# A change to a kernel

A Trainium2 kernel in Tile. Each change is traced through the code before it is run; then its result is given, and at the end why.

## The inputs

From the reference program:

~~~python
D_MODEL = 1024
BATCH = 1
SEQ = 256
DEPTH = 2
GRID_W = 64
HEAD_DIM = 64
A_Q_HEADS = 8
A_KV_HEADS = 2
A_GROUP = A_Q_HEADS // A_KV_HEADS
B_HEADS = 4
B_V_DIM = 2 * HEAD_DIM
A_WIDTH = A_Q_HEADS * HEAD_DIM
B_WIDTH = B_HEADS * B_V_DIM
A_Q_COLS = A_Q_HEADS * HEAD_DIM
A_KV_COLS = A_KV_HEADS * HEAD_DIM
B_QK_COLS = 2 * B_HEADS * HEAD_DIM
B_V_COLS = B_HEADS * B_V_DIM
IN_COLS = A_Q_COLS + 2 * A_KV_COLS + 2 * B_QK_COLS + B_V_COLS
N_BRANCH = 2
D_FF = 2816
Q_BLOCK = 128
ROPE_THETA = 10000.0
ROPE_AXIS_DIM = HEAD_DIM // 2
N_ADA = 9
EPS = 1e-6
CTX_LEN = 256
MIX_HALF = D_MODEL // 2
RET_HEADS = 4
RET_DV = MIX_HALF // RET_HEADS
RET_DK = RET_DV // 2
RET_DECAY_BASE = 5
GLA_HEADS = 4
GLA_DV = MIX_HALF // GLA_HEADS
GLA_DK = GLA_DV // 2
GLA_GATE_RANK = 16
GLA_GATE_TAU = 16.0
SCAN_CHUNK = 64
RET_QK = RET_HEADS * RET_DK
RET_V = RET_HEADS * RET_DV
GLA_QK = GLA_HEADS * GLA_DK
GLA_V = GLA_HEADS * GLA_DV
ATT_HEAD_DIM = 64
ATT_Q_HEADS = D_MODEL // ATT_HEAD_DIM
def setup_inputs(seed=0):
    out = dict(first_inputs(seed))
    for name, value in second_inputs(seed + 1).items():
        if name != "x":
            out[name + "_2"] = value
    return out
def setup_inputs(seed=0):
    import zlib
    import numpy as np
    out = dict(_drawn_inputs(seed))
    spreads = {}
    factors = {'ada_b': 4.479,
     'norm_g': 7.278,
     'qk_g': 8.0,
     'lam_p': 8.0,
     'subln_g': 8.0,
     'b_gate': 24.742,
     'final_g': 2.777,
     'ev_gla_gk_b_2': 8.0,
     'ev_gla_norm_g_2': 91.068,
     'od_sink_2': 34.157,
     'ev_ret_theta_2': 6.468}
    for name, (base, spread) in spreads.items():
        noise = np.random.default_rng([zlib.crc32(name.encode()), seed]).standard_normal(out[name].shape)
        drawn = base * np.exp(spread * noise) if base else spread * noise
        out[name] = __import__('jax').numpy.asarray(drawn.astype(out[name].dtype))
    for name, factor in factors.items():
        out[name] = (out[name] * factor).astype(out[name].dtype)
    return out
~~~

## The kernel

This version passes the check below. Parts that the changes do not touch are left out, as marked.

~~~python
import math
from contextlib import ExitStack, contextmanager
import numpy as np
import concourse.bass as bass
import concourse.tile as tile
from concourse import mybir
from concourse._compat import with_exitstack
F32 = mybir.dt.float32
F32R = mybir.dt.float32r
BF16 = mybir.dt.bfloat16
I32 = mybir.dt.int32
AF = mybir.ActivationFunctionType
# ... lines 13 to 15 left out
DRAM = bass.MemoryType.DRAM
P = 128
T = 256
D = 1024
KT = D // P
FF = 2816
# ... lines 22 to 28 stand in the diff
    inv = (f(1.0) / (f(10000.0) ** (np.arange(0, 32, 2, dtype=f) / f(32)))).astype(f)
    def rope(row, col):
        c = np.zeros((T, 64), f)
        s = np.zeros((T, 64), f)
        for sec, pos in enumerate((row, col)):
# ... lines 34 to 39 left out
    def tiles(a):
# ... lines 41 to 45 left out
    s_, t_ = t[:, None], t[None, :]
# ... lines 47 to 77 left out
class Stream:
    def __init__(self, name, nraw, nw, ps_t, ps_n):
        self.name = name
        self.nraw = nraw
        self.nw = nw
        self.ps_t = ps_t
# ... lines 84 to 115 stand in the diff
    load(ident, A["k_f"][:, 0:128])
    identb = tl([P, P], BF16, "identb")
    nc.vector.tensor_copy(identb, ident)
    def const(c0, n, tag):
        t = pl([P, n], F32, tag)
        load(t, A["k_f"][:, c0 : c0 + n])
# ... lines 122 to 131 left out
    nc.gpsimd.memset(ones, 1.0)
    mhalf = tl([P, 16], F32, "mhalf")
    nc.gpsimd.memset(mhalf, -0.5)
    cc = tl([P, 24], F32, "cc")
    load(cc, A["cvec"])
# ... lines 137 to 194 stand in the diff
    def bg(n):
        for _ in range(min(n, len(queue))):
            queue.pop(0)()
    def need(*keys):
        while any(k not in scratch for k in keys):
            queue.pop(0)()
# ... lines 201 to 217 stand in the diff
        nc.scalar.copy(h, src)
        nc.vector.tensor_sub(l, src, h)
        return h, l
    def wload(S, ap, a, b):
        r = tl([P, D], F32, "rawx", X.nraw)
# ... lines 223 to 226 left out
        hv = h[:, : a * b].rearrange("p (a b) -> p a b", a=a)
        lv = l[:, : a * b].rearrange("p (a b) -> p a b", a=a)
# ... lines 229 to 234 left out
        mm(o, lhsT=lh, rhs=rh, start=first, stop=False)
        mm(o, lhsT=lh, rhs=rl, start=False, stop=False)
        mm(o, lhsT=ll, rhs=rh, start=False, stop=last)
    def proj_T(S, nT, W, c0, ps, nk=KT, n=256):
        tr_product(ps, nT, [wcols(S, W, k0, 4, c0, n) for k0 in range(0, nk, 4)], nk, n)
    def tr_product(ps, nT, ws, nk=KT, n=256):
        for b in range(n // P):
            o = ps[:, b * T : b * T + T]
            c = slice(b * P, b * P + P)
            for k in range(nk):
                wh, wl = ws[k // 4]
                nh, nl = nT(k)
                mm3(o, wh[:, k % 4, c], wl[:, k % 4, c], nh, nl, k == 0, k == nk - 1)
    def nat_product(o, nT, ws, t):
        tt = slice(t * P, t * P + P)
        for k in range(KT):
            wh, wl = ws[k // 4]
            nh, nl = nT(k)
            mm3(o, nh[:, tt], nl[:, tt], wh[:, k % 4, :], wl[:, k % 4, :], k == 0, k == KT - 1)
    def proj_N(S, nT, W, c0, outs):
        ws = [wcols(S, W, k0, 4, c0, 256) for k0 in (0, 4)]
        for t in range(2):
            nat_product(outs[t], nT, ws, t)
# ... lines 258 to 274 stand in the diff
        nc.scalar.activation(junk, x, AF.Square, accum_out=ss)
# ... lines 276 to 282 stand in the diff
                c = slice(kg * 512, kg * 512 + 512)
                n = b2()
                if rms:
                    nc.vector.scalar_tensor_tensor(n, xs[t][:, c], r, G[:, c], ALU.mult, ALU.mult)
                else:
# ... lines 288 to 294 stand in the diff
                c = slice(j * 512, j * 512 + 512)
                x = xs[t][:, c]
                tmp = b2()
                nc.vector.tensor_mul(tmp, accs[t][j], gate[:, c])
                if alpha is None:
# ... lines 300 to 303 left out
    def hidden_split(src, scale=None):
        hh, hl = b2(dt=F32R), b2(dt=F32R)
        if scale is None:
            nc.scalar.copy(hh, src)
            nc.vector.tensor_sub(hl, src, hh)
        else:
# ... lines 310 to 317 stand in the diff
            return tiles[k // 2][0][:, c], tiles[k // 2][1][:, c]
        return f
    def down(S, accs, hT, Wd, k0, nk, first, last):
        for k in range(nk):
            wh, wl = wload(S, Wd[(k0 + k) * P : (k0 + k + 1) * P, :].unsqueeze(1), 1, D)
            for t in range(2):
                tt = slice(t * P, t * P + P)
                for j in range(2):
                    c = slice(j * 512, j * 512 + 512)
                    hh, hl = hT(k)
                    mm3(accs[t][j], hh[:, tt], hl[:, tt], wh[:, 0, c], wl[:, 0, c], first and k == 0, last and k == nk - 1)
    def ffn(S, nT, wg, wu, wd, nbg):
        accs = [[bank("acc") for _ in range(2)] for _ in range(2)]
        NP = FF // 256
        for p in range(NP):
            pg = bank("gu")
            proj_T(S, nT, wg, p * 256, pg)
            pu = bank("gu")
            proj_T(S, nT, wu, p * 256, pu)
# ... lines 337 to 349 stand in the diff
        return ap.unsqueeze(2).broadcast_to([P, n, m])
    def bh(ap, n):
        return ap.unsqueeze(1).broadcast_to([P, n, ap.shape[-1]])
    def rope(src, nh, cos, sin, dst3, view):
# ... lines 354 to 359 left out
        for a, b in ((0, 16), (16, 0)):
            sv = sin3[:, :, a : a + 16].unsqueeze(1).broadcast_to([P, nh, 2, 16])
            nc.vector.tensor_mul(d4[:, :, :, a : a + 16], s4[:, :, :, b : b + 16], sv)
        nc.vector.tensor_add(dst3, view(t1), view(t2))
    def mixing(S, l, nT):
# ... lines 365 to 468 left out
        for i, sc in ((0, 0.125), (1, None)):
# ... lines 470 to 483 left out
        for t in range(2):
# ... lines 485 to 515 left out
            for b in range(2):
                pv = pt[:, b * 256 : b * 256 + 256].rearrange("p (b t) -> p b t", b=2)
                hv, lv = [a.rearrange("p (b t) -> p b t", b=2)[:, :, tt] for a in od[b]]
# ... lines 519 to 561 left out
    def layer_norm(S, xs, g, b):
        for t in range(2):
            x = xs[t]
            st = tl([P, 2, 6], F32, "bnst" + S.name, 2)
# ... lines 566 to 573 left out
    def mlp(S, nT, w1, w2):
        accs = [[bank("acc") for _ in range(2)] for _ in range(2)]
        NP = FF2 // 256
        for p in range(NP):
            ps = bank("gu")
            proj_T(S, nT, w1, p * 256, ps)
            hd = b2()
            nc.scalar.activation(hd, ps, AF.Relu)
            nc.scalar.activation(hd, hd, AF.Square)
            down(S, accs, kpairs([hidden_split(hd)]), w2, 2 * p, 2, p == 0, p == NP - 1)
            bg(2)
        return accs
    keep = {}
# ... lines 587 to 593 stand in the diff
        nc.vector.tensor_mul(yy, yy, xx)
        nc.vector.tensor_mul(y2, yy, yy)
        nc.vector.memset(acc, 1.0 / 19)
        for i in range(8, -1, -1):
            nc.vector.tensor_mul(acc, acc, y2)
            nc.vector.tensor_scalar_add(acc, acc, 1.0 / (2 * i + 1))
# ... lines 600 to 606 stand in the diff
        W = A["ev_w_in_2"][0]
        own = n == "c"
        def pr_T(c0):
            ps = bank(S.ps_t)
            proj_T(S, nT, W, c0, ps)
# ... lines 612 to 620 left out
        lgam = keep["lgam"]
# ... lines 622 to 628 left out
        def states(kd, v, tag):
            ps = bank("mi")
            for dr in range(2):
                for p in range(2):
# ... lines 633 to 638 left out
                    c = slice((2 * dr + p) * P, (2 * dr + p) * P + P)
                    for e in range(2):
                        h = 2 * p + e
                        for t in range(2):
                            mm(
# ... lines 644 to 656 stand in the diff
            for b in range(2):
                pg = pr_T(c0 + b * 256)
                g = b2()
                nc.scalar.activation(g, pg, AF.Tanh, scale=0.5)
                nc.vector.scalar_tensor_tensor(g, g, 1.0, pg, ALU.add, ALU.mult)
# ... lines 662 to 668 left out
        with phase_pool("ret" + n):
# ... lines 670 to 685 left out
            if own:
                for dr, ramp in enumerate((ramp_dn, ramp_up)):
                    o = b2()
                    nc.vector.scalar_tensor_tensor(
                        o.rearrange("p (a t) -> p a t", a=2), ka.rearrange("p (a t) -> p a t", a=2), 0.125,
                        powers(ramp, dr, False), ALU.mult, ALU.mult,
                    )
                    kd.append(o)
# ... lines 694 to 700 stand in the diff
                nc.vector.tensor_scalar_mul(d, pn[0], lgam[:, h : h + 1])
                nc.vector.scalar_tensor_tensor(d, pn[1], lgam[:, 4 + h : 5 + h], d, ALU.mult, ALU.add)
                nc.scalar.activation(d, d, AF.Exp)
                r = slice(64 * (h % 2), 64 * (h % 2) + 64)
# ... lines 705 to 714 left out
            for t in range(2):
                pso = bank(S.ps_n)
                for h in range(4):
# ... lines 718 to 724 left out
                    if not own:
                        for dr in range(2):
                            q = (h // 2) * T + t * P
                            mm(o, lhsT=qd[dr][:, q : q + P], rhs=S0[:, dr, h, :], start=False, stop=dr == 1)
# ... lines 729 to 738 stand in the diff
            nc.gpsimd.memset(gkw, 0.0)
            for dr in range(2):
                load(gkw[96 + 16 * dr : 112 + 16 * dr, dr * 256 : dr * 256 + 256], A["ev_gla_gk_w_2"][0, dr])
            gkb = rows_bcast(A["ev_gla_gk_b_2"][0].rearrange("a d -> (a d)"), 512, "gkb")
            ng = pl([P, 1], F32, "glang")
# ... lines 744 to 747 left out
            for k in range(KT):
                nh, nl = nT(k)
# ... lines 750 to 764 left out
            qb = b2()
            nc.scalar.mul(qb, pq, 0.125)
            pk = pr_T(1792)
            kb = b2()
            nc.scalar.copy(kb, pk)
# ... lines 770 to 776 stand in the diff
                tabs = []
                for dr in range(2):
                    E = pl([P, 2, 4, P], F32, "E4", 1)
                    Ei = pl([P, 2, P], F32, "Ei", 1)
# ... lines 781 to 787 stand in the diff
                        nc.scalar.activation(E[:, t, :, :], ps.rearrange("p (m t) -> p m t", m=4), AF.Exp, scale=1.0 / 16)
                        nc.scalar.activation(Ei[:, t, :], ps[:, 0:P], AF.Exp, scale=-1.0 / 16)
                    qdec, kinv, qx, kx = [pl([P, 2, P], F32, nm, 2) for nm in ("qdec", "kinv", "qx", "kx")]
                    kend = pl([P, 2, 64], F32, "kend", 2)
                    cs = slice(64 * dr, 64 * dr + 64)
# ... lines 793 to 798 left out
                    tot = [E[:, t, 2, 127:128] if dr == 0 else E[:, t, 2, 0:1] for t in range(2)]
                    q0 = None
                    if not own:
                        q0 = pl([P, P], F32, "q0", 2)
# ... lines 803 to 808 left out
                for e in range(2):
# ... lines 810 to 812 left out
                    for dr in range(2):
                        qdec, kinv, kend, qx, kx, q0 = tabs[dr]
# ... lines 815 to 823 left out
                    for dr in range(2):
                        qdec, kinv, kend, qx, kx, q0 = tabs[dr]
# ... lines 826 to 828 left out
                    for t in range(2):
# ... lines 830 to 836 left out
                        if not own:
                            for dr in range(2):
                                qdec, kinv, kend, qx, kx, q0 = tabs[dr]
# ... lines 840 to 845 left out
    def window():
# ... lines 847 to 855 left out
        ps = bank("mi")
# ... lines 857 to 861 left out
        ps = bank("mi")
# ... lines 863 to 867 left out
        ps = bank("gu")
# ... lines 869 to 880 left out
        for half in range(2):
# ... lines 882 to 885 left out
            for t in range(2):
# ... lines 887 to 896 left out
                for b in range(2):
                    pv = pt[:, b * 256 : b * 256 + 256].rearrange("p (b t) -> p b t", b=2)
# ... lines 899 to 902 left out
            for e in range(2):
# ... lines 904 to 906 left out
                for gp in range(2):
                    PT = []
                    for g in (2 * gp, 2 * gp + 1):
                        hq = kv * 4 + g
                        pT = pl([P, 4, T], F32, "PT4", 3)
                        for t in range(2):
# ... lines 913 to 932 left out
                            copy = nc.scalar.copy if t == 0 else nc.vector.tensor_copy
# ... lines 934 to 943 left out
        accs = [[bank("acc") for _ in range(2)] for _ in range(2)]
        down(X, accs, kpairs(oT), A["od_w_out_2"][0], 0, KT, True, True)
        return accs
    names = ["sh1", "sc1", "g1", "sh2", "sc2", "g2", "sh3", "sc3", "g3"]
    kinds = {"sh": "sh", "sc": "sc"}
# ... lines 949 to 955 stand in the diff
    for i in range(0, len(seq), 2):
        enqueue_pair(seq[i : i + 2])
    names2 = ["sh1", "sc1", "g1", "sh2", "sc2", "g2"]
    w0, w1 = A["w_mod_2"][0], A["w_mod_2"][1]
    for v, nme in enumerate(names2):
        kind = kinds.get(nme[:2], "gate")
        enqueue_pair([("C" + nme + "_0", w0, A["b_mod_2"][0], v, "c_ctx", kind, None), ("X" + nme + "_0", w0, A["b_mod_2"][0], v, "c_2", kind, None)])
    for v in range(2):
        kind = kinds.get(names2[v][:2], "gate")
        enqueue_pair([("C" + names2[v] + "_1", w1, A["b_mod_2"][1], v, "c_ctx", kind, None), ("X" + names2[v] + "_1", w1, A["b_mod_2"][1], v, "c_2", kind, None)])
    rest = [("X" + names2[v] + "_1", w1, A["b_mod_2"][1], v, "c_2", kinds.get(names2[v][:2], "gate"), None) for v in range(2, 6)]
    enqueue_pair(rest[0:2])
    enqueue_pair(rest[2:4])
    xs = []
    for t in range(2):
# ... lines 971 to 991 stand in the diff
        if l:
            need(f"sh1_{l}", f"sc1_{l}")
            G, SH = mod_get(f"sc1_{l}"), mod_get(f"sh1_{l}")
        nT = modulated(X, xs, G, SH, True)
        accs = ffn(X, nT, A["ffn_wg"][l, 0], A["ffn_wu"][l, 0], A["ffn_wd"][l, 0], 6)
# ... lines 997 to 1000 left out
        nT = modulated(X, xs, mod_get(f"sc2_{l}"), mod_get(f"sh2_{l}"), True)
# ... lines 1002 to 1007 left out
        nT = modulated(X, xs, mod_get(f"sc3_{l}"), mod_get(f"sh3_{l}"), True)
# ... lines 1009 to 1023 left out
    res = {"c": xc, "x": xs}
    for n in ("c", "x"):
        S = streams[n]
        u = n.upper()
        need(u + "sh1_0", u + "sc1_0")
        nT = modulated(S, res[n], mod_get(u + "sc1_0"), mod_get(u + "sh1_0"), False)
# ... lines 1030 to 1037 left out
        nT = modulated(S, res[n], mod_get(u + "sc2_0"), mod_get(u + "sh2_0"), False)
# ... lines 1039 to 1048 left out
    dump("sx1", xs)
    need("Xsh2_1", "Xsc2_1", "Xg2_1")
    nT = modulated(X, xs, mod_get("Xsc2_1"), mod_get("Xsh2_1"), False)
    accs = mlp(X, nT, A["mlp_w1_2"][1], A["mlp_w2_2"][1])
    residual(X, xs, accs, mod_get("Xg2_1"), ALPHA)
# ... lines 1054 to 1059 stand in the diff
        return np.ascontiguousarray(v.reshape(-1, P).T)
    cvec = np.concatenate([columns(a.pop(n)) for n in ("c", "c_2", "c_ctx_2")], axis=1)
    a["cvec"] = np.ascontiguousarray(cvec)
    b = a.pop("b_gate")
    a["bgate_c"] = np.ascontiguousarray(np.stack([columns(b[l]) for l in range(2)]))
# ... lines 1065 to 1070 left out
def kernel(**inputs):
# ... lines 1072 to 1074 left out
    arrays, args = {}, {}
    for name, a in host_arrays(inputs).items():
        arrays[f"in_{name}"] = a
        args[name] = nc.dram_tensor(f"in_{name}", a.shape, mybir.dt.from_np(a.dtype), kind="ExternalInput").ap()
# ... lines 1079 to 1083 left out
~~~

## The check

Each version is built for the chip and then run in the instruction-level simulator with its race detector on. The run must end, and the outputs must be finite and agree with the reference within bounds. A version can fail by a data race, a semaphore race, a deadlock, NaN or inf, wrong values, a read of memory that it has not written, or a refusal by the build. The simulator fills memory that was never written with NaN and refuses most reads of bytes that still belong to an earlier tile. Tile gives a tile its slot at its first write; tiles of one tag take their slots in the order in which the code first writes them, while other ready work may be reordered; a deadlock over slots is found when the kernel is built. The race detector takes semaphore waits and drains, with what follows from them, as order. Queue order serves between TensorE's matmuls and transposes, except in the row-tile case below; on another engine it does not order a compute instruction's write after an earlier compute instruction's read, whatever the distance. It also counts as data races, when nothing orders them, two engines on one PSUM bank and 32-partition quadrant, reads included; two matmuls from different row tiles of one tiling mode into one bank and quadrant; and two Pool instructions in which different Q7 cores both read or both write the same 16 partitions, the cores being counted from each operand's start partition. A wait on an engine's compute instruction covers its earlier compute instructions. Most reads of SBUF or PSUM bytes last written under another tensor's name are refused, padding included.

## Change 1, to the kernel above

~~~diff
--- before.py
+++ after.py
@@ -22,7 +22,369 @@
 FF2 = 4096
 ALPHA = 4.0 ** 0.25
 NEG = -1.0e30
-B2_BUFS = 28
+B2_BUFS = 14
+B2R_BUFS = 26
+F4_BUFS = 7
+SIZES = {16: 24, 128: 6, 256: 8, 512: 0, 1024: 0}
+VERBOSE = False
+class Op:
+    __slots__ = ("eng", "fns", "dur", "nbytes", "deps", "succ", "allocs", "tiles", "prio", "idx", "table", "acc")
+class Plan:
+    ENGINES = ("PE", "ACT", "DVE", "POOL", "SP")
+    SETS = {AF.Silu: 1, AF.Tanh: 3, AF.Exp: 2, AF.Ln: 4}
+    MERGE = 1400.0
+    def __init__(self, nc, sb, ps):
+        self.nc = nc
+        self.pools = {False: sb, True: ps}
+        self.bufs = {}
+        self.slots = {}
+        self.base = {}
+        self.slot_of = {}
+        self.count = 0
+        self.ops = []
+        self.tag_of = {}
+        self.first = {}
+        self.hist = {}
+        for attr, eng in (("tensor", "PE"), ("scalar", "ACT"), ("vector", "DVE"), ("gpsimd", "POOL"), ("sync", "SP")):
+            setattr(self, attr, _Engine(self, getattr(nc, attr), eng))
+    def tile(self, tag, cols, dt, bufs):
+        if tag not in self.bufs:
+            pool = self.pools[tag in PSUM_TAGS]
+            self.bufs[tag] = bufs
+            self.slots[tag] = [pool.tile([P, cols], dt, name=f"{tag}{i}", tag=f"{tag}{i}") for i in range(bufs)]
+            self.base[self.slots[tag][0].tensor.name] = tag
+        self.count += 1
+        self.tag_of[self.count] = tag
+        return bass.AP(self.slots[tag][0].tensor, self.count * P * cols, [[cols, P], [1, cols]])
+    def dram(self, t):
+        self.tag_of[t.tensor.name] = "dram"
+        return t
+    def which(self, ap):
+        name = ap.tensor.name
+        if name in self.base:
+            return ap.offset // (P * ap.tensor.shape[1])
+        return name if name in self.tag_of else None
+    def placed(self, ap):
+        name = ap.tensor.name
+        if name not in self.base:
+            return ap
+        row = ap.tensor.shape[1]
+        t, offset = divmod(ap.offset, P * row)
+        return bass.AP(self.slots[self.base[name]][self.slot_of[t]].tensor, offset, ap.ap)
+    @staticmethod
+    def region(ap):
+        row = ap.tensor.shape[1]
+        dims = list(ap.ap)
+        p0, c0 = divmod(ap.offset % (P * row), row)
+        n = dims[0][1]
+        step = dims[0][0] // row if n > 1 else 1
+        p1 = p0 + (n - 1) * max(step, 1) + 1
+        mask, width = 1, 1
+        for st, cnt in sorted((d for d in dims[1:] if d[0] and d[1] > 1), key=lambda d: d[0]):
+            if st == width and mask == (1 << width) - 1:
+                mask = (1 << (width * cnt)) - 1
+            else:
+                m = 0
+                for i in range(cnt):
+                    m |= mask << (st * i)
+                mask = m
+            width += st * (cnt - 1)
+        return p0, p1, mask << c0
+    def record(self, eng, fn, outs, ins, dur, nbytes=0, table=0):
+        acc = []
+        for aps, wr in ((ins, False), (outs, True)):
+            for ap in aps:
+                name = self.which(ap)
+                if name is None:
+                    continue
+                tag = self.tag_of[name]
+                if tag in PSUM_TAGS or tag == "dram":
+                    acc.append((name, wr, 0, P, 1))
+                else:
+                    acc.append((name, wr, *self.region(ap)))
+        last = self.ops[-1] if self.ops else None
+        merge = (
+            eng == "PE" and last is not None and last.eng == "PE" and last.dur + dur <= self.MERGE
+            and {a[0] for a in acc if a[1]} == {a[0] for a in last.acc if a[1]}
+        )
+        if merge:
+            op = last
+            op.fns.append(fn)
+            op.dur += dur
+        else:
+            op = Op()
+            op.eng, op.fns, op.dur, op.nbytes, op.table = eng, [fn], dur, nbytes, table
+            op.deps, op.succ, op.allocs, op.tiles, op.acc = set(), [], [], set(), []
+            op.idx = len(self.ops)
+            self.ops.append(op)
+        i = op.idx
+        for name, wr, p0, p1, m in acc:
+            h = self.hist.setdefault(name, [])
+            for j, w2, q0, q1, m2 in h:
+                if j != i and (wr or w2) and p0 < q1 and q0 < p1 and m & m2:
+                    op.deps.add(j)
+            if wr and name not in self.first:
+                self.first[name] = i
+                op.allocs.append(name)
+            op.tiles.add(name)
+        for a in acc:
+            h = self.hist[a[0]]
+            e = (i, *a[1:])
+            if e not in h[-4:]:
+                if a[1]:
+                    h[:] = [x for x in h if not (a[2] <= x[2] and x[3] <= a[3] and (x[4] & ~a[4]) == 0 and x[0] != i)]
+                h.append(e)
+        op.acc.extend(acc)
+    def levels(self):
+        ops = self.ops
+        for op in ops:
+            for d in op.deps:
+                ops[d].succ.append(op.idx)
+        for op in reversed(ops):
+            best = 0.0
+            for s in op.succ:
+                o = ops[s]
+                best = max(best, o.prio + (60.0 if o.eng != op.eng else 0.0))
+            op.prio = best + op.dur + (LATENCY + op.nbytes / DMA_RATE if op.nbytes else 0.0)
+    def need(self):
+        last = {}
+        for op in self.ops:
+            for n in op.tiles:
+                last[n] = op.idx
+        ends = {}
+        for n, i in last.items():
+            ends.setdefault(i, []).append(n)
+        live, peak = {}, {}
+        for op in self.ops:
+            for n in op.allocs:
+                t = self.tag_of[n]
+                live[t] = live.get(t, 0) + 1
+                peak[t] = max(peak.get(t, 0), live[t])
+            for n in ends.get(op.idx, ()):
+                live[self.tag_of[n]] -= 1
+        return peak
+    def schedule(self, verbose=False):
+        import heapq
+        ops = self.ops
+        self.levels()
+        peak = self.need()
+        for t, n in peak.items():
+            if t in self.bufs and n > self.bufs[t]:
+                raise ValueError(f"tag {t}: the program takes {n} slots of {self.bufs[t]}")
+        users = {}
+        for op in ops:
+            for n in op.tiles:
+                users[n] = users.get(n, 0) + 1
+        free = {t: list(range(n)) for t, n in self.bufs.items()}
+        pend = {t: [] for t in self.bufs}
+        for op in reversed(ops):
+            for n in op.allocs:
+                if self.tag_of[n] in pend:
+                    pend[self.tag_of[n]].append(n)
+        allocated = set()
+        ahead = {t: 0 for t in self.bufs}
+        ahead_set = {t: set() for t in self.bufs}
+        ndep = [len(op.deps) for op in ops]
+        ready_t = [0.0] * len(ops)
+        ready = {e: {} for e in self.ENGINES}
+        waiting = {e: [] for e in self.ENGINES}
+        avail = {e: 0.0 for e in self.ENGINES}
+        busy = {e: 0.0 for e in self.ENGINES}
+        dma_free = 0.0
+        seq = []
+        table = 0
+        def put(op):
+            heapq.heappush(waiting[op.eng], (ready_t[op.idx], op.idx))
+        def admit(e, t):
+            w = waiting[e]
+            while w and w[0][0] <= t:
+                _, i = heapq.heappop(w)
+                op = ops[i]
+                key = tuple(sorted(self.tag_of[n] for n in op.allocs if self.tag_of[n] in self.bufs))
+                heapq.heappush(ready[e].setdefault(key, []), (-op.prio, i))
+        def can(op):
+            for n in op.allocs:
+                t = self.tag_of[n]
+                if t not in free:
+                    continue
+                if not free[t]:
+                    return False
+                p = pend[t]
+                while p and p[-1] in allocated:
+                    p.pop()
+                if p and p[-1] != n and ahead[t] >= self.bufs[t] - peak[t]:
+                    return False
+            return True
+        def take(op):
+            for n in op.allocs:
+                allocated.add(n)
+                t = self.tag_of[n]
+                if t not in free:
+                    continue
+                self.slot_of[n] = free[t].pop(0)
+                p = pend[t]
+                while p and p[-1] in allocated:
+                    m = p.pop()
+                    if m in ahead_set[t]:
+                        ahead_set[t].discard(m)
+                        ahead[t] -= 1
+                if p and n in p:
+                    ahead[t] += 1
+                    ahead_set[t].add(n)
+        for op in ops:
+            if not ndep[op.idx]:
+                put(op)
+        events = [0.0]
+        done = []
+        n = 0
+        while n < len(ops):
+            if not events:
+                stuck = {e: [(k, h[0]) for k, h in ready[e].items() if h] for e in self.ENGINES}
+                raise ValueError(f"the slots do not suffice: {stuck} {free}")
+            t = heapq.heappop(events)
+            while events and events[0] <= t:
+                heapq.heappop(events)
+            while done and done[0][0] <= t:
+                _, i = heapq.heappop(done)
+                for name in ops[i].tiles:
+                    users[name] -= 1
+                    if not users[name] and self.tag_of[name] in free:
+                        free[self.tag_of[name]].append(self.slot_of[name])
+            progress = True
+            while progress:
+                progress = False
+                for e in self.ENGINES:
+                    if avail[e] > t:
+                        continue
+                    admit(e, t)
+                    best = None
+                    for key, h in ready[e].items():
+                        if not h:
+                            continue
+                        cand = h[0] if can(ops[h[0][1]]) else None
+                        if cand is None and key:
+                            for c in sorted(h)[:12]:
+                                if can(ops[c[1]]):
+                                    cand = c
+                                    break
+                            if cand is None:
+                                for c in h:
+                                    if any(pend[self.tag_of[m]] and pend[self.tag_of[m]][-1] == m for m in ops[c[1]].allocs if self.tag_of[m] in free) and can(ops[c[1]]):
+                                        cand = c
+                                        break
+                        if cand is not None and (best is None or cand < best[0]):
+                            best = (cand, key)
+                    if best is None:
+                        if waiting[e]:
+                            heapq.heappush(events, waiting[e][0][0])
+                        continue
+                    (pr, i), key = best
+                    h = ready[e][key]
+                    if h[0] == (pr, i):
+                        heapq.heappop(h)
+                    else:
+                        h.remove((pr, i))
+                        heapq.heapify(h)
+                    op = ops[i]
+                    take(op)
+                    dur = op.dur
+                    if e == "ACT" and op.table and op.table != table and not (op.table == 3 and table in (1, 2)):
+                        dur += 1300.0
+                        table = op.table if op.table != 3 else 2
+                    end = t + dur
+                    avail[e] = end
+                    busy[e] += dur
+                    fin = end
+                    if op.nbytes:
+                        s = max(end + 500.0, dma_free)
+                        dma_free = s + op.nbytes / DMA_RATE
+                        fin = dma_free + LATENCY
+                    seq.append(i)
+                    n += 1
+                    heapq.heappush(events, end)
+                    heapq.heappush(events, fin)
+                    heapq.heappush(done, (fin, i))
+                    for sx in op.succ:
+                        o = ops[sx]
+                        lat = 60.0 if o.eng != e or op.nbytes else 0.0
+                        ready_t[sx] = max(ready_t[sx], fin + lat)
+                        ndep[sx] -= 1
+                        if not ndep[sx]:
+                            put(o)
+                    progress = True
+        self.predicted = max(x for x in avail.values())
+        self.busy = busy
+        if verbose:
+            print("predicted", self.predicted / 1e3, {e: round(b / 1e3) for e, b in busy.items()}, "peak", peak)
+        return seq
+    def emit(self, tc, verbose=False):
+        seq = self.schedule(verbose)
+        with tc.manual_schedule():
+            for i in seq:
+                for fn in self.ops[i].fns:
+                    fn()
+class _Engine:
+    def __init__(self, plan, engine, name):
+        self.plan, self.engine, self.name = plan, engine, name
+    def __getattr__(self, what):
+        f = getattr(self.engine, what)
+        plan, eng = self.plan, self.name
+        def call(*args, **kw):
+            allargs = list(args) + [kw[k] for k in kw]
+            is_ap = [a for a in allargs if isinstance(a, bass.AP)]
+            out = args[0]
+            outs = [out]
+            if kw.get("accum_out") is not None:
+                outs.append(kw["accum_out"])
+            ins = [a for a in is_ap if all(a is not o for o in outs)]
+            if what == "copy_predicated" or (what == "matmul" and not kw.get("start", True)):
+                ins.append(out)
+            n = 1
+            for s in out.shape[1:]:
+                n *= s
+            nbytes, table = 0, 0
+            if what == "dma_start":
+                tot = 1
+                for s in out.shape:
+                    tot *= s
+                dur, nbytes = 60.0, tot * 4
+            elif what == "matmul":
+                l, r = kw["lhsT"], kw["rhs"]
+                m = l.shape[-1]
+                if r.dtype == F32:
+                    full = max(214.0 if l.shape[0] * m > 4096 else 150.0, 1.676 * n)
+                    dur = full * {64: 0.565, 32: 0.272}.get(m, 1.0) if n >= 256 else full
+                else:
+                    dur = max(107.0 if r.dtype == F32R else 60.0, 0.423 * n)
+            elif what == "transpose":
+                dur = 110.0
+            elif eng == "ACT":
+                dur = 190.0 + 0.833 * n
+                for k in ("bias", "scale"):
+                    if isinstance(kw.get(k), bass.AP):
+                        dur += 45.0
+                fn = args[2] if len(args) > 2 else kw.get("func")
+                table = plan.SETS.get(fn, 0) if what == "activation" else 0
+            elif eng == "DVE":
+                if what in ("tensor_reduce", "reduce_sum", "bn_stats"):
+                    i = args[1]
+                    n = 1
+                    for s in i.shape[1:]:
+                        n *= s
+                fast = what in ("tensor_copy", "tensor_scalar", "tensor_scalar_mul", "tensor_scalar_add", "memset") and all(
+                    plan.tag_of.get(plan.which(a)) not in PSUM_TAGS for a in is_ap
+                )
+                dur = 70.0 + (0.52 if fast else 1.042) * n
+            else:
+                dur = 250.0 + (140.0 if what == "tensor_tensor" else 1.0) * n
+            def issue():
+                put = lambda a: plan.placed(a) if isinstance(a, bass.AP) else a
+                f(*[put(a) for a in args], **{k: put(a) for k, a in kw.items()})
+            plan.record(eng, issue, outs, ins, dur, nbytes, table)
+        return call
+DMA_RATE = 345.0
+LATENCY = 1700.0
+PSUM_TAGS = ("acc", "gu", "mi")
 def shape_constants():
     f = np.float32
     t = np.arange(T)
@@ -84,32 +446,55 @@
         self.ps_n = ps_n
 @with_exitstack
 def two_blocks_kernel(ctx: ExitStack, tc: tile.TileContext, A: dict, out: bass.AP, dumps=None):
-    nc = tc.nc
-    mm = nc.tensor.matmul
     sb = ctx.enter_context(tc.tile_pool(name="sb", bufs=1))
     psp = ctx.enter_context(tc.tile_pool(name="ps", bufs=1, space=PSUM))
     drp = ctx.enter_context(tc.tile_pool(name="dr", bufs=1, space=DRAM))
+    nc = Plan(tc.nc, sb, psp)
+    mm = nc.tensor.matmul
     PS_BUFS = {"acc": 4, "gu": 2, "mi": 2}
     phase = []
-    def tl(shape, dt=F32, tag=None, bufs=1):
-        return sb.tile(list(shape), dt, name=tag, tag=tag, bufs=bufs)
-    def pl(shape, dt=F32, tag=None, bufs=1):
-        return phase[-1].tile(list(shape), dt, name=tag, tag=tag, bufs=bufs)
+    def shaped(t, shape):
+        n = 1
+        for x in shape[1:]:
+            n *= x
+        v = t[:, :n]
+        if len(shape) == 3:
+            v = v.rearrange("p (a b) -> p a b", a=shape[1])
+        elif len(shape) == 4:
+            v = v.rearrange("p (a b c) -> p a b c", a=shape[1], b=shape[2])
+        elif len(shape) == 5:
+            v = v.rearrange("p (a b c d) -> p a b c d", a=shape[1], b=shape[2], c=shape[3])
+        return v
+    def tl(shape, dt=F32, tag=None, nb=1):
+        n = 1
+        for x in shape[1:]:
+            n *= x
+        return shaped(nc.tile(tag, n, dt, nb), shape)
+    def pl(shape, dt=F32, tag=None, nb=1):
+        n = 1
+        for x in shape[1:]:
+            n *= x
+        if dt == BF16:
+            return shaped(nc.tile("pb", 512, dt, 3), shape)
+        size = next(z for z in SIZES if z >= n)
+        if size == 512:
+            return shaped(b2(dt), shape)
+        k = "r" if dt == F32R else "i" if dt == I32 else ""
+        if size == 1024:
+            return shaped(nc.tile("f4", 1024, dt, F4_BUFS), shape)
+        return shaped(nc.tile(f"p{k}{size}", size, dt, SIZES[size] if k == "" else {"r256": 2, "i256": 1}[f"{k}{size}"]), shape)
     @contextmanager
     def phase_pool(name):
-        with tc.tile_pool(name=name, bufs=1) as pool:
-            phase.append(pool)
-            yield
-            phase.pop()
+        yield
     def bank(tag):
-        return psp.tile([P, 512], F32, name=tag, tag=tag, bufs=PS_BUFS[tag])
+        return nc.tile(tag, 512, F32, PS_BUFS[tag])
     def load(dst, src):
         nc.sync.dma_start(dst, src)
     def dump(name, ap_list):
         if dumps and name in dumps:
             for i, a in enumerate(ap_list):
                 nc.sync.dma_start(dumps[name][i], a)
-    X = Stream("x", 5, 4, "gu", "acc")
+    X = Stream("x", 6, 4, "gu", "acc")
     C = Stream("c", 4, 3, "gu", "acc")
     streams = {"x": X, "c": C}
     ident = tl([P, P], F32, "ident")
@@ -137,58 +522,58 @@
     sc_all = tl([P, 24], F32, "sc_all")
     nc.scalar.activation(sc_all, cc, AF.Silu)
     cvec = {n: sc_all[:, 8 * i : 8 * i + 8] for i, n in enumerate(("c", "c_2", "c_ctx"))}
-    zb = tl([P, D], F32, "zb")
-    nc.gpsimd.memset(zb, 0.0)
+    def f4():
+        return nc.tile("f4", 1024, F32, F4_BUFS)
     def b2(dt=F32):
-        return sb.tile([P, 1024 if dt == BF16 else 512], dt, name="b2", tag="b2", bufs=B2_BUFS)
+        if dt == BF16:
+            return nc.tile("junk", 1024, dt, 1)
+        return nc.tile("b2r" if dt == F32R else "b2", 512, dt, B2R_BUFS if dt == F32R else B2_BUFS)
     scratch = {}
     def mod_rows(W, b, v, cvs, tag="macc"):
-        z = zb
         res = {}
         def unit(k):
-            if k == 0:
-                load(z[0:1, :], b[v * D : (v + 1) * D].unsqueeze(0))
-            w = tl([P, D], F32, "rawm", 2)
+            w = tl([P, D], F32, "rawx", X.nraw)
             load(w, W[k * P : (k + 1) * P, v * D : (v + 1) * D])
             for c in cvs:
                 if k == 0:
-                    res[c] = tl([P, D], F32, tag, 2)
-                nc.vector.scalar_tensor_tensor(
-                    res[c], w, cvec[c][:, k : k + 1], z if k == 0 else res[c], ALU.mult, ALU.add
-                )
+                    res[c] = f4()
+                    nc.vector.tensor_scalar_mul(res[c], w, cvec[c][:, 0:1])
+                else:
+                    nc.vector.scalar_tensor_tensor(res[c], w, cvec[c][:, k : k + 1], res[c], ALU.mult, ALU.add)
         return res, [lambda k=k: unit(k) for k in range(KT)]
     def mod_pair(items):
         ps = bank("mi")
-        for i, (key, acc, kind, g) in enumerate(items):
+        for i, (key, acc, b, kind, g) in enumerate(items):
             for j in range(2):
                 q = 32 * (2 * i + j)
                 mm(ps[q : q + 32, :], lhsT=ones[:, 0:32], rhs=acc[:, j * 512 : j * 512 + 512], start=True, stop=True)
-        row = b2()
-        for i, (key, acc, kind, g) in enumerate(items):
+        row, br = b2(), b2()
+        def rows(dst, v, i):
+            for j in range(2):
+                q = 64 * i + 32 * j
+                load(dst[q : q + 32, :], v[j * 512 : j * 512 + 512].partition_broadcast(32))
+        for i, (key, acc, b, kind, g) in enumerate(items):
             p = slice(64 * i, 64 * i + 64)
-            if kind == "sc" and g is not None:
-                gr = b2()
-                for j in range(2):
-                    q = 64 * i + 32 * j
-                    load(gr[q : q + 32, :], g[j * 512 : j * 512 + 512].partition_broadcast(32))
-                nc.vector.scalar_tensor_tensor(row[p, :], ps[p, :], 1.0, gr[p, :], ALU.add, ALU.mult)
-            elif kind == "sc":
-                nc.vector.tensor_scalar_add(row[p, :], ps[p, :], 1.0)
-            elif kind == "half":
-                nc.scalar.mul(row[p, :], ps[p, :], 0.5)
+            rows(br, b, i)
+            if kind == "sc":
+                nc.vector.scalar_tensor_tensor(row[p, :], ps[p, :], 1.0, br[p, :], ALU.add, ALU.add)
+                if g is not None:
+                    gr = b2()
+                    rows(gr, g, i)
+                    nc.vector.tensor_mul(row[p, :], row[p, :], gr[p, :])
             else:
-                nc.scalar.copy(row[p, :], ps[p, :])
-            d = drp.tile([1, D], F32, name="mod_" + key, tag="mod_" + key)
+                nc.vector.tensor_add(row[p, :], ps[p, :], br[p, :])
+            d = nc.dram(drp.tile([1, D], F32, name="mod_" + key, tag="mod_" + key))
             for j in range(2):
                 q = 64 * i + 32 * j
                 nc.sync.dma_start(d[:, j * 512 : j * 512 + 512], row[q : q + 1, :])
             scratch[key] = d
-    def mod_get(key, tag="mod", bufs=3):
-        t = tl([P, D], F32, tag, bufs)
+    def mod_get(key):
+        t = f4()
         load(t, scratch[key][0, :].partition_broadcast(P))
         return t
     def mod_row(ap):
-        t = tl([P, D], F32, "mod", 3)
+        t = f4()
         load(t, ap.partition_broadcast(P))
         return t
     queue = []
@@ -201,17 +586,18 @@
     def enqueue_pair(specs):
         accs = []
         s0, s1 = specs
+        bias = [s[2][s[3] * D : (s[3] + 1) * D] for s in specs]
         if s0[1] is s1[1] and s0[3] == s1[3]:
             res, units = mod_rows(s0[1], s0[2], s0[3], [s0[4], s1[4]])
             queue.extend(units)
-            queue.append(lambda: mod_pair([(s[0], res[s[4]], s[5], s[6]) for s in specs]))
+            queue.append(lambda: mod_pair([(s[0], res[s[4]], bias[i], s[5], s[6]) for i, s in enumerate(specs)]))
         else:
             both = []
             for s in specs:
                 res, units = mod_rows(s[1], s[2], s[3], [s[4]])
                 both.append(res)
                 queue.extend(units)
-            queue.append(lambda: mod_pair([(s[0], both[i][s[4]], s[5], s[6]) for i, s in enumerate(specs)]))
+            queue.append(lambda: mod_pair([(s[0], both[i][s[4]], bias[i], s[5], s[6]) for i, s in enumerate(specs)]))
     def split(src, shape, tag, bufs):
         h = tl(shape, F32R, tag + "h", bufs)
         l = tl(shape, F32R, tag + "l", bufs)
@@ -258,17 +644,15 @@
     def pow_rsqrt(dst, src, n, scale, eps):
         nc.vector.tensor_scalar(dst, src, scale, eps, ALU.mult, ALU.add)
         nc.gpsimd.tensor_tensor(dst, dst, mhalf[:, 0:n], ALU.pow)
-    def new_T(S, tag):
-        return tl([P, KT, T], F32R, tag + "h"), tl([P, KT, T], F32R, tag + "l")
     def transpose4(S, nT, src, kg, t):
-        nh, nl = nT
         ps = bank(S.ps_t)
         for k in range(4):
             nc.tensor.transpose(ps[:, k * P : k * P + P], src[:, k * P : k * P + P], ident)
-        pv = ps.rearrange("p (k t) -> p k t", k=4)
-        hv = nh[:, kg * 4 : kg * 4 + 4, t * P : t * P + P]
-        nc.scalar.copy(hv, pv)
-        nc.vector.tensor_sub(nl[:, kg * 4 : kg * 4 + 4, t * P : t * P + P], pv, hv)
+        for i in range(2):
+            pv = ps[:, i * T : i * T + T].rearrange("p (k t) -> p k t", k=2)
+            hv, lv = [a.rearrange("p (k t) -> p k t", k=2)[:, :, t * P : t * P + P] for a in nT[2 * kg + i]]
+            nc.scalar.copy(hv, pv)
+            nc.vector.tensor_sub(lv, pv, hv)
     def rms_rstd(S, x, eps=1e-6):
         junk = b2(dt=BF16)
         ss = tl([P, 1], F32, "ss" + S.name, 4)
@@ -276,7 +660,7 @@
         pow_rsqrt(ss, ss, 1, 1.0 / D, eps)
         return ss
     def modulated(S, xs, G, SH, rms):
-        nT = new_T(S, "nT")
+        nT = [(b2(dt=F32R), b2(dt=F32R)) for _ in range(4)]
         for t in range(2):
             r = rms_rstd(S, xs[t]) if rms else None
             for kg in range(2):
@@ -288,7 +672,7 @@
                     nc.vector.tensor_mul(n, xs[t][:, c], G[:, c])
                 nc.vector.tensor_add(n, n, SH[:, c])
                 transpose4(S, nT, n, kg, t)
-        return kview(nT)
+        return kpairs(nT)
     def residual(S, xs, accs, gate, alpha=None):
         for t in range(2):
             for j in range(2):
@@ -310,8 +694,6 @@
             nc.scalar.mul(hh, src, scale)
             nc.vector.scalar_tensor_tensor(hl, src, scale, hh, ALU.mult, ALU.subtract)
         return hh, hl
-    def kview(nT):
-        return lambda k: (nT[0][:, k, :], nT[1][:, k, :])
     def kpairs(tiles):
         def f(k):
             c = slice((k % 2) * T, (k % 2) * T + T)
@@ -337,13 +719,13 @@
             sg, hd = b2(), b2()
             nc.scalar.activation(sg, pg, AF.Silu)
             nc.vector.tensor_mul(hd, sg, pu)
-            hh, hl = hidden_split(hd)
+            hh, hl = hidden_split(hd, 0.5)
             hT = lambda k: (hh[:, k * T : k * T + T], hl[:, k * T : k * T + T])
             down(S, accs, hT, wd, 2 * p, 2, p == 0, p == NP - 1)
             bg(nbg)
         return accs
-    def rows_bcast(ap, n, tag, bufs=1):
-        t = pl([P, n], F32, tag, bufs)
+    def rows_bcast(ap, n, tag):
+        t = pl([P, n], F32, tag)
         load(t, ap.partition_broadcast(P))
         return t
     def b3(ap, n, m):
@@ -587,7 +969,8 @@
     def decays():
         lgam = tl([P, 12], F32, "lgam")
         load(lgam, A["theta_c"])
-        xx, yy, y2, acc, m = [tl([P, 12], F32, f"lg{i}") for i in range(5)]
+        xx, yy, y2, acc = [tl([P, 12], F32, f"lg{i}") for i in range(4)]
+        m = tl([P, 12], I32, "lgm")
         nc.scalar.activation(xx, lgam, AF.Exp)
         nc.vector.tensor_scalar(yy, xx, -1.0, 2.0, ALU.mult, ALU.add)
         nc.vector.reciprocal(yy, yy)
@@ -600,7 +983,7 @@
         nc.vector.scalar_tensor_tensor(acc, acc, -2.0, yy, ALU.mult, ALU.mult)
         nc.scalar.activation(lgam, xx, AF.Ln, bias=1.0, scale=-1.0)
         nc.vector.tensor_scalar(m, xx, 0.5, None, ALU.is_le)
-        nc.vector.copy_predicated(lgam, m.bitcast(I32), acc)
+        nc.vector.copy_predicated(lgam, m, acc)
         keep["lgam"] = lgam
     def retention_gla(n, nT):
         S = streams[n]
@@ -644,13 +1027,18 @@
                                 ps[64 * e : 64 * e + 64, c], lhsT=kn[:, t * P + 64 * e : t * P + 64 * e + 64],
                                 rhs=v[t][:, h * P : h * P + P], start=t == 0, stop=t == 1,
                             )
-            st = tl([P, 2, 4, P], F32, tag)
-            nc.gpsimd.memset(st, 0.0)
-            pv = ps.rearrange("p (r a c) -> p r a c", r=2, a=2)
+            st = tl([P, 512], F32, tag)
+            nc.scalar.copy(st, ps)
+            return st
+        def padded(st):
+            z = f4().rearrange("p (r h c) -> p r h c", r=2, h=4)
+            nc.gpsimd.memset(z, 0.0)
+            sv = st.rearrange("p (r a c) -> p r a c", r=2, a=2)
             for e in range(2):
                 r = slice(64 * e, 64 * e + 64)
-                nc.scalar.copy(st.rearrange("p r (a e) c -> p r a e c", e=2)[r, :, :, e, :], pv[r])
-            return st
+                for dr in range(2):
+                    nc.scalar.copy(z[r, dr].rearrange("p (a e) c -> p a e c", e=2)[:, :, e, :], sv[r, dr])
+            return z
         y = []
         def finish(po, c0, scale):
             ons = [head_rms(S, po[t], 4) for t in range(2)]
@@ -694,7 +1082,7 @@
             va = pr_N(512)
             if own:
                 keep["S0r"] = states(kd, va, "S0r")
-            S0 = keep["S0r"]
+            S0 = None if own else padded(keep["S0r"])
             Ms = []
             for h in range(4):
                 d = pl([P, 2 * T], F32, "DT", 2)
@@ -729,10 +1117,11 @@
                 po.append(pso)
             finish(po, 1024, 0.5)
         with phase_pool("gla" + n):
-            masks = pl([P, 1024], F32R, "k_cums")
+            masks = [b2(dt=F32R), b2(dt=F32R)]
             mr = tl([P, D], F32, "rawx", X.nraw)
             load(mr, A["k_cums"])
-            nc.vector.tensor_copy(masks, mr)
+            for dr in range(2):
+                nc.vector.tensor_copy(masks[dr], mr[:, dr * 512 : dr * 512 + 512])
             le = pl([P, 256], I32, "k_le")
             load(le, A["k_le"])
             gkw = pl([P, 512], F32, "gkw")
@@ -770,7 +1159,7 @@
             vb = pr_N(2048)
             kd = [b2(), b2()] if own else None
             po = [bank(S.ps_n) for _ in range(2)]
-            S0 = None if own else keep["S0g"]
+            S0 = None if own else padded(keep["S0g"])
             for p in range(2):
                 q3 = qb[:, p * T : p * T + T].rearrange("p (t c) -> p t c", t=2)
                 k3 = kb[:, p * T : p * T + T].rearrange("p (t c) -> p t c", t=2)
@@ -781,7 +1170,7 @@
                     for t in range(2):
                         ps = bank(S.ps_t)
                         c = slice(dr * 256 + p * P, dr * 256 + p * P + P)
-                        mk = masks[:, dr * 512 : dr * 512 + 512]
+                        mk = masks[dr]
                         lh, ll = las[t]
                         mm(ps, lhsT=lh[:, c], rhs=mk, start=True, stop=False)
                         mm(ps, lhsT=ll[:, c], rhs=mk, start=False, stop=True)
@@ -949,7 +1338,7 @@
     seq = []
     for l in range(2):
         for v, nme in enumerate(names):
-            kind = kinds.get(nme[:2], "gate" if nme == "g2" else "half")
+            kind = kinds.get(nme[:2], "gate")
             row = A["norm_g"][l, int(nme[-1]) - 1] if kind == "sc" else None
             seq.append((f"{nme}_{l}", A["ada_w"][l], A["ada_b"][l], v, "c", kind, row))
     first, seq = seq[:2], seq[2:]
@@ -971,21 +1360,23 @@
         x = tl([P, D], F32, "resx", 2)
         load(x, A["x"][0, t * P : t * P + P, :])
         xs.append(x)
-    gb0 = tl([P, D], F32, "mod", 3)
-    load(gb0, A["norm_g"][0, 0].partition_broadcast(P))
+    gb0 = mod_row(A["norm_g"][0, 0])
     made = []
     for key, W, b, v, c, kind, row in first:
         res, units = mod_rows(W, b, v, [c])
         for u in units:
             u()
-        t_ = tl([P, D], F32, "mod", 3)
+        t_ = f4()
+        br = mod_row(b[v * D : (v + 1) * D])
         for j in range(2):
+            cs = slice(j * 512, j * 512 + 512)
             ps = bank("mi")
             mm(ps, lhsT=ones, rhs=res[c][:, j * 512 : j * 512 + 512], start=True, stop=True)
             if kind == "sc":
-                nc.vector.scalar_tensor_tensor(t_[:, j * 512 : j * 512 + 512], ps, 1.0, gb0[:, j * 512 : j * 512 + 512], ALU.add, ALU.mult)
+                nc.vector.scalar_tensor_tensor(t_[:, cs], ps, 1.0, br[:, cs], ALU.add, ALU.add)
+                nc.vector.tensor_mul(t_[:, cs], t_[:, cs], gb0[:, cs])
             else:
-                nc.scalar.copy(t_[:, j * 512 : j * 512 + 512], ps)
+                nc.vector.tensor_add(t_[:, cs], ps, br[:, cs])
         made.append(t_)
     SH, G = made
     for l in range(2):
@@ -1054,6 +1445,7 @@
     layer_norm(X, xs, mod_row(A["ln_g_2"][1, 1]), mod_row(A["ln_b_2"][1, 1]))
     for t in range(2):
         nc.sync.dma_start(out[0, t * P : t * P + P, :], xs[t])
+    nc.emit(tc, VERBOSE)
 def host_arrays(inputs):
     a = {n: np.ascontiguousarray(v) for n, v in inputs.items()}
     def columns(v):
~~~

### Trace

**Step 1. Hunks in diff order.**
- Constants: `B2_BUFS` 28 to 14; new `B2R_BUFS`, `F4_BUFS`, `SIZES`; classes `Plan`, `Op`, `_Engine`, which record instructions and emit them later.
- Kernel head: `nc` becomes a `Plan`; `tl`, `pl`, `bank` return virtual APs; `phase_pool` opens nothing; `X` takes nraw 6.
- Modulation: `zb`, `rawm`, `macc` and `mod` go; `f4` arrives; the bias is added after the ones-matmul, in `mod_pair`.
- `enqueue_pair`: passes bias slices.
- `new_T`/`kview` become four pairs of `b2r` tiles read by `kpairs`.
- `ffn`: `hidden_split(hd, 0.5)`; kind "half" is gone.
- `decays`: `m` becomes an I32 tile.
- `states`: compact [P,512] state, expanded by `padded`; masks are split in two.
- Seq kinds, the first modulation pair, and `nc.emit` at the end.

**Step 2. Virtual addresses.** `tile` returns offset `self.count * P * cols` on slot 0's tensor. `placed` does `divmod(ap.offset, P * row)` with row equal to `tensor.shape[1]`. For "b2" and count 10 the base is 655,360; a slice at partition 64, column 256 adds 33,024, below 65,536, so divmod gives (10, 33024). The last element of a tile is 65,535, still below. `count` starts at 1 and is never reused. Tags keep one width: b2 512, f4 1024, `p{size}` its size. The mapping is exact.

**Step 3. Are dependencies lost for in-place operations?** `ins` drops arguments that are the same object as the output, as in `nc.vector.tensor_mul(yy, yy, xx)`. The read is unrecorded, but the same region is recorded as a write, and `(wr or w2)` makes a write depend on earlier writes and reads alike. Matmuls with start=False and `copy_predicated` append `out`. `accum_out` joins `outs`. Nothing drops out.

**Step 4. Region masks.** For [1,512]: st 1 equals width 1, mask becomes 512 ones, width 512. For a transposed write `[:, :, t*P:...]` with dims [256,2],[1,128]: 128 ones, then the else branch shifts by 0 and 256. Correct. Zero-step dims are dropped. History pruning removes an entry only when the new write covers both its partitions and its mask, and that write has already taken the dependency.

**Step 5. PSUM order.** Could reordering let one group's start clear another's bits? PSUM accesses are recorded as `(name, wr, 0, P, 1)`, so every pair of writes into one bank tile keeps program order. Each of the eight slots is [P,512] F32, exactly one bank. PE merging joins only into `self.ops[-1]`, so no operation lies between and no cycle can form. A bank goes to a new tile only after `users[name]` reaches zero.

**Step 6. Does physical slot reuse race?** The slot is one persistent tensor, and `fn()` issues real instructions on it, so Tile tracks the true accesses and creates the semaphores. The list `seq` appends an operation only after its predecessors have been issued. A slot enters `free` only when all its users are in `seq`. A wrong time estimate costs time only.

**Step 7. Can the planner get stuck?** Take the earliest unissued operation in program order. Everything before it is issued and eventually done, so its tile is at the top of `pend[t]`. Tiles live from earlier operations are bounded by the peak, and tiles taken ahead by `ahead[t] >= self.bufs[t] - peak[t]`. A slot is therefore free. The third search finds such an operation beyond the first 12. Emission is one total order, so no cyclic slot wait follows.

**Step 8. Peaks against bufs.** A peak above bufs raises ValueError. Tag p256 has 8: `qdec, kinv, qx, kx` for two directions make 8, and `Ei` is a ninth name. Liveness starts at first write: in dr=1 four old tiles plus `Ei`, then the new ones as written. If the last read of `Ei` comes before the fourth new tile, the peak is 8. Those lines (793 to 798) are left out. For f4 the first pair needs gb0, the first `t_`, `res`, `t_`, `br`: 5 of 7. In the FFN at most two accumulators run beside a few modulation rows. Printed lines show no excess.

**Step 9. Space.** In bytes per partition: b2 28,672; b2r 53,248; f4 28,672; p16 1,536; p128 3,072; p256 8,192; r256 2,048; i256 1,024; pb 3,072; junk 2,048; rawx 24,576; residuals 16,384 if `xc` has two tiles as `xs` does; S0r and S0g 4,096; ident, identb, ones about 1,280. That is 177,920. Split weights, if 4 pairs of [P,1024], add 32,768: 210,688, against about 212,992 (208 KiB usable, by the Trainium skill's page "SBUF — State Buffer"). Small tags take nearly 2,000 bytes. The sum is tight but fits; the weight tags are in left-out lines, so it stays an estimate.

**Step 10. Modulation values.** Before, the bias sat in row 0 of the accumulator and was summed by the ones. Now `row = (ps + 1 + br)` times `gr`, or `ps + br`. `rows` loads columns 0:512 at partitions 64i..64i+31 and 512:1024 at 64i+32..64i+63, matching the `ps` layout. Each DVE instruction has one PSUM input, and SBUF pairs start in the same quadrant. At k=0 `tensor_scalar_mul` writes `res[c]` before any read, so removing `zb` leaves nothing unwritten.

**Step 11. The factor 0.5.** "half" applied to g1 and g3, the FFN gates; g2 was already "gate". `ffn` now halves the hidden value, with `hl = src*scale - hh`. Both FFNs carry it; `mlp` calls `hidden_split(hd)` without it and its gates never had it. The product is unchanged.

**Step 12. States.** `ps` is fully written: c covers four 128-column blocks, rows 64e both halves. `padded` memsets 1024 columns, then copies `sv[r, dr]` [64,2,128] into `[:, :, e, :]`, head 2a+e, as before. The memset and copies overlap in region, so they are ordered. `S0` is None for the owner and read only under `if not own`.

**Step 13. nT and masks.** `nT[2 * kg + i]` holds k = 4kg+2i and the next; `kpairs` reads `tiles[k // 2]` at column (k % 2)*256. k=5 gives tile 2, columns 256:512, written with kg=1, i=0, second block. `masks[dr]` equals the old slice.

**Step 14. decays.** `is_le` into an I32 tile converts 1.0 to integer 1; the predicate needs nonzero only. The former bitcast would have changed the tensor behind the virtual AP; it is gone.

**Step 15. DRAM rows.** `nc.dram(...)` registers the name, so loads depend on both half-row stores; "dram" is absent from `free` and skipped there.

**Step 16. Weighing.** No printed line gives a wrong value, a lost order or an unwritten read. The riskiest new access is a recycled slot under a virtual AP, closed by `users[name]` together with Tile's own tracking of the real tensor. What remains is a build refusal over space or a tag peak decided in left-out lines. The forecast is a pass.

Verdict before the run: it passes the check (chance of passing: 77 in 100).

### Result

The version produced NaN or inf.

~~~text
NonfiniteError: bnstx0_261 has 512 nonfinite elements, 33.33333333333333%
~~~

## Trying a fix

The message counts 512 nonfinite elements in `bnstx0_261`, a third of 128 × 12; it names where NaN or inf surfaced. `record` orders two SBUF accesses only where their regions overlap, yet only the op of a tile's first write stands in `op.allocs`. A second write into other columns (`transpose4` for t=1, the other half of `t_`, likely the second half of `st`) can therefore enter `seq` before the slot is taken. `emit` later resolves both through the final `slot_of`, so the early write lands in a slot another tile still holds, and either one's data is overwritten. The change's line `if j != i and (wr or w2) and p0 < q1 and q0 < p1 and m & m2:` set this off. Every later access needs a dependency on the allocating op; `record` serves all tags at once.

~~~diff
--- before.py
+++ after.py
@@ -127,4 +127,6 @@
                 self.first[name] = i
                 op.allocs.append(name)
+            elif self.first.get(name, i) != i:
+                op.deps.add(self.first[name])
             op.tiles.add(name)
         for a in acc:
~~~

With the added edge no access can be issued before its tile owns a slot, and `users` keeps that slot until the last access is done. Edges point only to earlier ops, so no cycle arises; peaks in program order, slot counts and space stay the same. The emission order changes, which could expose a second fault in left-out lines or another source of the nonfinite values, since the message does not show the first bad write. A pass is the likelier outcome. Chance of passing: 85 in 100.

The patched version passed the check.

The pass confirms that the missing order behind the first write caused the failure, on this input and in the simulator; the patched version was not run on a chip. It does not show which write was the harmful one or how the overwritten data became NaN or inf, and `st` was a guess at left-out lines. The patch cures the fault and keeps the whole change. It gives up a little freedom: the plan now holds a disjoint write until the allocating operation's estimated end, although the slot is taken at its issue.

## Why change 1 failed

A planner that assigns slots itself must order every access to a tile after the operation that takes its slot; an order by overlapping data does not give that. Before the change Tile gave each tile its slot at its first write, whichever part that wrote. A chip would be harmed too, by the code: Tile faithfully orders an issued sequence that already overwrites live data.

The trace in hindsight. Step 6 went wrong. It held that "A slot enters `free` only when all its users are in `seq`" and rested the rest on Tile's tracking of the real tensor. That bounds the end of a slot's use. The beginning was never tested: whether a user can be in `seq` before `take` assigns the slot. Tile cannot help, since it sees one persistent tensor and not the virtual tiles.

Step 4 checked the region masks as correct without asking what follows when two accesses do not meet. Step 13 then passed over just such a case, the token halves of one `nT` tile, and step 10 another, the 32-partition loads of `br`. Setting `m & m2` beside `for n in op.allocs` in `can` would have shown it.

Step 3's "Nothing drops out" holds for the overlapping accesses that it asked about. Step 5 holds: PSUM tiles are recorded as whole, so each later write there overlaps the first. Step 16 named the right risk, a recycled slot, and closed it with the wrong line. Its claim that no printed line gives a lost order is false: `record` and `can`, both printed, leave a disjoint write unordered against the operation that takes the slot.

To carry over. Where a hand-written scheduler assigns slots at a tile's first write but tracks dependencies by region, check that every other access to the tile, including a write to a disjoint part, is ordered after the operation that takes the slot.
